# A change to a kernel

A Trainium2 kernel in Tile. Each change is traced through the code before it is run; then its result is given, and at the end why.

## The inputs

From the reference program:

~~~python
D_MODEL = 1024
BATCH = 1
SEQ = 2048
DEPTH = 1
DEC_BATCH = 8
DEC_SEQ = 4
PAST_LEN = 16384
PAGE_SIZE = 128
N_META = 16
S5_WIDTH = D_MODEL // 2
S5_GROUP = 16
S5_GROUPS = S5_WIDTH // S5_GROUP
S5_STATE = 64
GDN_HEADS = 4
GDN_DK = 128
GDN_DV = 128
GDN_KW = GDN_HEADS * GDN_DK
GDN_VW = GDN_HEADS * GDN_DV
QKV_W = 2 * GDN_KW + GDN_VW
CONV_W = 4
CHUNK = 64
D_FF = ((8 * D_MODEL + 3 * 256 - 1) // (3 * 256)) * 256
IN_W = S5_WIDTH + QKV_W + GDN_VW + 2 * GDN_HEADS + 2 * D_MODEL
EPS = 1e-6
kernel_name = "hybrid_s5_gated_deltanet_step"
F32 = jnp.float32
~~~

The reference program's inputs, by name, type and shape:

~~~text
x_prompt: float32 [1, 2048, 1024]
x_sample: float32 [8, 4, 1024]
state_s5_re: float32 [1, 8, 32, 64]
state_s5_im: float32 [1, 8, 32, 64]
state_gdn: float32 [1, 8, 4, 128, 128]
state_conv: float32 [1, 8, 3, 1536]
meta_tokens: float32 [16, 1024]
norm_mix_pre: float32 [1, 1024]
norm_mix_post: float32 [1, 1024]
norm_ffn_pre: float32 [1, 1024]
norm_ffn_post: float32 [1, 1024]
w_in: float32 [1, 1024, 4616]
s5_A_re: float32 [1, 32, 64]
s5_A_im: float32 [1, 32, 64]
s5_B_re: float32 [1, 32, 64, 16]
s5_B_im: float32 [1, 32, 64, 16]
s5_C_re: float32 [1, 32, 16, 64]
s5_C_im: float32 [1, 32, 16, 64]
s5_log_dt: float32 [1, 32]
s5_D: float32 [1, 512]
w_s5_glu_a: float32 [1, 512, 1024]
w_s5_glu_b: float32 [1, 512, 1024]
gdn_conv_w: float32 [1, 4, 1536]
gdn_A_log: float32 [1, 4]
gdn_dt_bias: float32 [1, 4]
gdn_norm: float32 [1, 128]
w_gdn_out: float32 [1, 512, 1024]
w_out: float32 [1, 1024, 1024]
w_ffn_gate: float32 [1, 1024, 2816]
w_ffn_up: float32 [1, 1024, 2816]
w_ffn_down: float32 [1, 2816, 1024]
~~~

## The kernel

This version passes the check below. Parts that the changes do not touch are left out, as marked.

~~~python
import math
from contextlib import ExitStack
import concourse.bass as bass
import concourse.tile as tile
from concourse import mybir
F32 = mybir.dt.float32
F32R = mybir.dt.float32r
I32 = mybir.dt.int32
BF16 = mybir.dt.bfloat16
AF = mybir.ActivationFunctionType
OP = mybir.AluOpType
PSUM = bass.MemoryType.PSUM
P = 128
D = 1024
NM = 16
SEQ = 2048
NB = 4
BLK = SEQ // NB
NSQ = 8
TS = 4
SMP = NSQ * TS
H = 4
FF = 2816
# ... lines 24 to 26 left out
NL = (NM + SEQ) // 8
UW = NL + 16
YW = NL + 8
SPC = 64
QW = SPC + SEQ
# ... lines 32 to 36 left out
PW = 560
CW = 592
def ap_of(t, off, dims):
    return bass.AP(tensor=t.tensor, offset=t.offset + off, ap=[list(d) for d in dims])
class Trunk:
    def __init__(self, ctx, tc, io, upto=99):
        self.ctx, self.tc, self.nc, self.io = ctx, tc, tc.nc, io
# ... lines 44 to 49 left out
    def pool(self, name, bufs, stack=None, **kw):
        return (stack or self.ctx).enter_context(self.tc.tile_pool(name=name, bufs=bufs, **kw))
    def c2(self, name):
        return self.cv.tile([P, CW], F32, tag="c2", bufs=self.nc2, name=name)
    def g2(self, name):
        return self.gd.tile([P, H, P], F32, tag="g2", bufs=8, name=name)
# ... lines 56 to 70 left out
    def exp(self, out, x, tag):
# ... lines 72 to 82 left out
        cs = [1.0 / math.factorial(i) for i in range(8)]
        v.tensor_scalar(n, r, cs[7], None, op0=OP.mult)
        for i in range(6, 0, -1):
            v.scalar_tensor_tensor(n, n, cs[i], r, op0=OP.add, op1=OP.mult)
# ... lines 87 to 93 stand in the diff
        for src, c0, c1, a in parts:
            dst = raw[:, c0:c1]
            if a:
                dst = dst.rearrange("p (a m) -> p a m", a=a)
# ... lines 98 to 106 stand in the diff
        kt = k // P
        return ap_of(w, c0, [[n, P], [P * n, kt], [1, m]])
    def mm3(self, ps, wh, wl, xh, xl, first, last):
        t = self.nc.tensor
        t.matmul(ps, wh, xh, start=first, stop=False)
        t.matmul(ps, wh, xl, start=False, stop=False)
        t.matmul(ps, wl, xh, start=False, stop=last)
    def constants(self):
# ... lines 115 to 123 stand in the diff
        nc.vector.tensor_scalar(self.ident, jp, 0.0, None, op0=OP.is_equal)
        self.triu = c.tile([P, P], F32, name="triu")
# ... lines 126 to 129 left out
        perm = self.small.tile([P, P], F32, tag="permn", bufs=1, name="permn")
        nc.vector.tensor_scalar(self.perm, jp, 64.0, None, op0=OP.is_equal)
        nc.vector.tensor_scalar(perm, jp, -64.0, None, op0=OP.is_equal)
# ... lines 133 to 144 stand in the diff
        nc.sync.dma_start(self.cw, ap_of(self.io["gdn_conv_w"], 0, [[1, P], [1536, 4], [P, 12]]))
        self.alog = c.tile([P, H], F32, name="alog")
        nc.sync.dma_start(self.alog, ap_of(self.io["gdn_A_log"], 0, [[0, P], [1, H]]))
        self.dtb = c.tile([P, H], F32, name="dtb")
        nc.sync.dma_start(self.dtb, ap_of(self.io["gdn_dt_bias"], 0, [[0, P], [1, H]]))
# ... lines 150 to 152 left out
    def load_tokens(self, b, meta):
        nc, io = self.nc, self.io
        xp, xs, mt = io["x_prompt"], io["x_sample"], io["meta_tokens"]
        for i in range(5 if b == 0 else 4):
            t = self.tm.tile([P, D], F32, tag="tm", name="xt")
            if meta and b == 0:
# ... lines 159 to 162 left out
                nc.sync.dma_start(t[n0:n1], ap_of(xp, (P * i - NM + n0) * D, [[D, n1 - n0], [1, D]]))
                if i == 4:
                    nc.sync.dma_start(t[NM:NM + SMP], xs)
                yield t, P if i < 4 else NM + SMP, P * i
            elif i < 4:
                nc.sync.dma_start(t, ap_of(xp, (BLK * b + P * i) * D, [[D, P], [1, D]]))
                yield t, P, P * i
            else:
                nc.sync.dma_start(t[0:SMP], xs)
                yield t, SMP, BLK
    def rstd_of(self, tiles, tag):
# ... lines 174 to 177 left out
        if any(r < P for _, r, _ in tiles):
            nc.vector.memset(ss, 1.0)
        for i, (t, r, _) in enumerate(tiles):
# ... lines 181 to 189 left out
            y = t if inplace else self.tm.tile([P, D], F32, tag="tm", name="xn")
            nc.vector.tensor_scalar(y[:r], t[:r], rs[:r, i:i + 1], None, op0=OP.mult)
            ys.append((y, r, c))
        c0 = tiles[0][2]
# ... lines 194 to 215 left out
    def proj(self, ps, wh, wl, xh, xl, m, c0, c1, kts=8, koff=0, first=True, last=True):
# ... lines 217 to 221 left out
    def p1_setup(self):
        nc, io = self.nc, self.io
        z = self.const.tile([P, 64], F32, name="zero")
        nc.vector.memset(z, 0.0)
        self.zero = z
        for m in range(4):
            for s, c in ((4, NL), (0, NL + 8)):
                nc.sync.dma_start(self.u_d[P * m:P * m + P, s:s + 4, c:c + 8],
                                  z[:, 0:32].rearrange("p (s n) -> p s n", s=4))
        for m in range(12):
            nc.sync.dma_start(ap_of(self.qkv_d, m * P * QW + NM, [[QW, P], [1, 16]]), z[:, 0:16])
        sts = []
        for i in range(2):
            st = self.tm.tile([P, D], F32, tag="tm", name="stc")[:24, :768]
            nc.sync.dma_start(st, io["state_conv"].rearrange("o b j w -> (o b j) w")[:, 768 * i:768 * i + 768])
            sts.append(st)
        self.stT = self.p1c.tile([P, 12, NSQ, 3], F32, name="stT")
        for m in range(12):
            ps = self.pt.tile([P, BLK], F32, tag="pt", name="pst")
            nc.tensor.transpose(ps[:, 0:24], sts[m // 6][:, m % 6 * P:(m % 6 + 1) * P], self.ident[:24, :24])
            nc.scalar.activation(self.stT[:, m].rearrange("p b j -> p (b j)"), ps[:, 0:24], AF.Copy)
        self.carry = [self.p1c.tile([P, 12, 3], F32, name=f"carry{i}") for i in range(2)]
        nc.vector.memset(self.carry[0], 0.0)
        self.cvo = self.p1c.tile([P, 12, 9, 3], F32, name="cvo")
    def colgroups(self, width):
        return [(0, width // 2), (width // 2, width)] if width > BLK else [(0, width)]
    def p1_u(self, b, m, xh, xl, w):
        nc = self.nc
        width = PW if b == 0 else BLK
# ... lines 251 to 253 left out
        for c0, c1 in self.colgroups(width):
            ps = self.pm.tile([P, BLK], F32, tag="pm", name="psu")[:, :c1 - c0]
# ... lines 256 to 267 left out
    def p1_qkv(self, b, m, xh, xl, w_):
        nc = self.nc
        width = PW if b == 0 else BLK
        np_ = NM + BLK if b == 0 else BLK
        raw = self.c2("raw")
# ... lines 273 to 277 left out
        for c0, c1 in self.colgroups(width):
            ps = self.pm.tile([P, BLK], F32, tag="pm", name="psq")[:, :c1 - c0]
# ... lines 280 to 312 left out
    def gdn_setup(self):
        nc, c = self.nc, self.const
        ii = c.tile([SPC, SPC], I32, name="ii")
        ip = c.tile([SPC, 1], I32, name="ip")
        idf = c.tile([SPC, SPC], F32, name="idf")
        idp = c.tile([SPC, 1], F32, name="idp")
        nc.gpsimd.iota(ii, pattern=[[1, SPC]], base=0, channel_multiplier=0)
        nc.gpsimd.iota(ip, pattern=[[0, 1]], base=0, channel_multiplier=1)
        for t, o, by_col in ((ii, idf, True), (ip, idp, False)):
            for a, sh in ((0, 4), (32, 2)):
                sl = (slice(None), slice(a, a + 32)) if by_col else (slice(a, a + 32), slice(None))
                nc.vector.tensor_scalar(t[sl], t[sl], sh, None, op0=OP.logical_shift_right)
            nc.vector.tensor_copy(o, t)
        self.seg = c.tile([SPC, SPC], F32, name="seg")
        nc.vector.tensor_scalar(self.seg, idf, idp[:, 0:1], None, op0=OP.is_equal)
        self.triu_s = c.tile([SPC, SPC], F32, name="triu_s")
        nc.vector.tensor_mul(self.triu_s, self.seg, self.triu[:SPC, :SPC])
        self.mlo_s = c.tile([SPC, SPC], F32, name="mlo_s")
        nc.vector.tensor_mul(self.mlo_s, self.seg, self.mlo[:SPC, :SPC])
        for nm in ("gc", "beta", "egc", "ekd", "egl", "c1", "cv_", "gg"):
            setattr(self, nm, c.tile([P, 17, H], F32, name="k_" + nm))
        self.egls = c.tile([P, NSQ, H], F32, name="egls")
        raw = c.tile([P, 8, 8], F32, name="abr")
        self.abh = c.tile([P, 64], F32R, name="abh")
        self.abl = c.tile([P, 64], F32R, name="abl")
        nc.sync.dma_start(raw, self.wcols(self.w_in, C_AB, 8))
        r = raw.rearrange("p a b -> p (a b)")
        nc.scalar.activation(self.abh, r, AF.Copy)
        nc.vector.tensor_sub(self.abl, r, self.abh.bitcast(F32))
        self.U = [self.gd.tile([P, H, P], F32, name=f"U{i}") for i in range(2)]
        self.T6 = [self.gd.tile([SPC, H, SPC], F32, name=f"T6{i}") for i in range(2)]
        for u in self.U + self.T6:
            nc.gpsimd.memset(u, 0.0)
        self.S = [self.gd.tile([P, H, P], F32, name=f"S{i}") for i in range(2)]
# ... lines 347 to 349 left out
    def p1_ab(self, b, xh, xl):
        nc, v = self.nc, self.nc.vector
        width = PW if b == 0 else BLK
        ab = self.c2("ab")[:8, :PW]
        for c0, c1 in self.colgroups(width):
            ps = self.pm.tile([P, BLK], F32, tag="pm", name="psa")[:8, :c1 - c0]
# ... lines 356 to 373 left out
        sl = slice(i0, i0 + n)
        sh = [P, 5, H]
# ... lines 376 to 385 left out
        cs = [2.0 / (2 * i + 1) for i in range(9)]
        v.tensor_scalar(pl, s2, cs[8], None, op0=OP.mult)
        for i in range(7, 0, -1):
            v.scalar_tensor_tensor(pl, pl, cs[i], s2, op0=OP.add, op1=OP.mult)
        v.scalar_tensor_tensor(pl, pl, cs[0], s, op0=OP.add, op1=OP.mult)
# ... lines 391 to 393 left out
        v.tensor_scalar(self.beta[:, sl], xa, 0.5, 0.5, op0=OP.mult, op1=OP.add)
# ... lines 395 to 401 left out
        if b == 0:
# ... lines 403 to 410 left out
            gs = self.small.tile([SPC, NSQ, H], F32, tag="gs", bufs=1, name="gs")
            v.tensor_tensor(gs, self.seg[:, 32:SPC:4, None].to_broadcast([SPC, NSQ, H]),
                            gg[:SPC, 0:1].to_broadcast([SPC, NSQ, H]), op=OP.mult)
            nc.tensor.matmul(pt[:, 384:416], self.ones[:SPC], gs.rearrange("p a b -> p (a b)"),
                             start=True, stop=True)
            ge = self.small.tile([P, 32], F32, tag="ge", bufs=1, name="ge")
# ... lines 417 to 420 left out
            nc.sync.dma_start(ap_of(self.gct_d, 0, [[P, H], [1, SPC]]), gt)
# ... lines 422 to 425 left out
        nc.sync.dma_start(ap_of(self.gct_d, (i0 + off) * H * P, [[P, m], [1, P]]), gt)
        v.tensor_sub(e, gl, self.gc[:, sl])
# ... lines 428 to 442 stand in the diff
        n = len(ch)
        i0 = ch[0][0]
        ssk = self.small.tile([P, 5, H], F32, tag="ssk", bufs=1, name="ssk")
        v.memset(ssk, 1.0)
        zs = []
# ... lines 448 to 454 stand in the diff
            dj = self.gd.tile([P, P], F32, tag="dj", bufs=1, name="dj")[:nt, :nt]
            for h in range(H):
                v.scalar_tensor_tensor(dj, ps[:, h], 1.0, self.ident[:nt, :nt], op0=OP.mult, op1=OP.mult,
                                       accum_out=ssk[:nt, i, h:h + 1])
            z = self.g2("Z")[:nt, :, :nt]
# ... lines 460 to 468 left out
            for h in range(H):
                v.scalar_tensor_tensor(z[:, h], z[:, h], rb[:nt, h:h + 1], msk, op0=OP.mult, op1=OP.mult)
            nc.sync.dma_start(ap_of(self.m_d, ci * P * H * P, [[H * P, nt], [P, H], [1, nt]]), z)
            yield
    def gdn_beta(self, chunks, v):
        nc = self.nc
        m = self.tm.tile([P, D], F32, tag="tm", name="bm").rearrange("p (a b) -> p a b", a=32)
        t = self.tm.tile([P, D], F32, tag="tm", name="bt").rearrange("p (a b) -> p a b", a=32)
        w = self.gd.tile([P, 256], F32, tag="bw", bufs=1, name="bw")
        np_ = 0
        for ci, nt, _ in chunks:
            for h in range(H):
                k = nt // 32
                nc.sync.dma_start(m[np_:np_ + k], ap_of(self.m_d, ci * P * H * P + h * P,
                                                        [[32 * H * P + 32, k], [H * P, 32], [1, 32]]))
                np_ += k
        yield
        v.tensor_scalar(t[:np_], m[:np_], -1.0, None, op0=OP.mult)
        v.memset(t[:np_].rearrange("p a b -> p (a b)")[:, 0:1024:33], 1.0)
        for j in range(1, 31):
            r = 31 - j
            wv = w[:np_, :r * j].rearrange("p (a b) -> p a b", a=r)
            v.tensor_tensor(wv, m[:np_, j + 1:, j:j + 1].to_broadcast([np_, r, j]),
                            t[:np_, j:j + 1, :j].to_broadcast([np_, r, j]), op=OP.mult)
            v.tensor_tensor(t[:np_, j + 1:, :j], t[:np_, j + 1:, :j], wv, op=OP.subtract)
            if j % 6 == 0:
                yield
        p0 = 0
        for ci, nt, _ in chunks:
            k = H * nt // 32
            if nt == P:
                nc.sync.dma_start(self.t_d[ci].rearrange("h k i j -> (h k) i j"), t[p0:p0 + k])
            else:
                for h in range(H):
# ... lines 503 to 523 stand in the diff
            for h in range(H):
                nc.tensor.matmul(px[a:a + 32, h, 0:32], M[a + 32:a + 64, h, a:a + 32], V[a + 32:a + 64, h],
                                 start=True, stop=True)
            v.tensor_copy(X[a:a + 32], px[a:a + 32, :, 0:32])
        po = self.gp.tile([P, H, P], F32, tag="gp", name="po")
        for h in range(H):
            for a in (0, 64):
                nc.tensor.matmul(po[a:a + 32, h, 0:32], T[a:a + 32, h], X[a:a + 32, h], start=True, stop=True)
            nc.tensor.matmul(po[32:64, h, 0:32], X[0:32, h], T[0:32, h], start=True, stop=True)
        T6 = self.T6[ci % 2]
        for a in (0, 64):
            nc.scalar.activation(U[a:a + 32, :, a + 32:a + 64], po[a:a + 32, :, 0:32], AF.Copy, scale=-1.0)
        nc.scalar.activation(T6[32:64, :, 0:32], po[32:64, :, 0:32], AF.Copy, scale=-1.0)
        for k in range(2):
            nc.gpsimd.tensor_copy(T6[32 * k:32 * k + 32, :, 32 * k:32 * k + 32], T[32 * k:32 * k + 32])
        px = self.gp.tile([P, H, P], F32, tag="gp", name="px")
        X2 = self.gd.tile([SPC, H, SPC], F32, tag="X2", bufs=1, name="X2")
        for h in range(H):
            nc.tensor.matmul(px[0:64, h, 0:64], M[64:128, h, 0:64], U[64:128, h, 64:128], start=True, stop=True)
        v.tensor_copy(X2, px[0:64, :, 0:64])
        po = self.gp.tile([P, H, P], F32, tag="gp", name="po")
        for h in range(H):
            nc.tensor.matmul(po[0:64, h, 0:64], T6[:, h], X2[:, h], start=True, stop=True)
        nc.scalar.activation(U[0:64, :, 64:128], po[0:64, :, 0:64], AF.Copy, scale=-1.0)
# ... lines 548 to 562 stand in the diff
        for h in range(H):
            nc.tensor.transpose(kp[:, h], x[:, 4 + h], self.ident)
        kd = self.g2("kd")[:n]
        v.tensor_tensor(kd, kp, self.bc(self.ekd, ci, n), op=OP.mult)
        vp = self.gp.tile([P, H, P], F32, tag="gp", name="vp")[:n]
        for h in range(H):
            nc.tensor.transpose(vp[:, h], xv[:, h], self.ident)
        vc = self.g2("vc")[:n]
        v.tensor_tensor(vc, vp, self.bc(self.cv_, ci, n), op=OP.mult)
        pq = self.gp.tile([P, H, P], F32, tag="gp", name="pq")[:n, :, :n]
        for h in range(H):
            nc.tensor.matmul(pq[:, h], x[:, 4 + h], x[:, h], start=True, stop=True)
        v.tensor_mul(e, pq, e)
        sq = self.g2("qsq")[:, :, :n]
        nc.scalar.activation(sq, x[:, 0:4], AF.Square)
        return x, U, kd, vc, e, sq
    def q_norm(self, sq, n):
        nc = self.nc
        pn = self.gp.tile([P, H, P], F32, tag="gp", name="pn")[:n, 0, 0:H]
        for h in range(H):
            nc.tensor.matmul(pn[:, h:h + 1], sq[:, h], self.ones[:, 0:1], start=True, stop=True)
        qn = self.small.tile([P, H], F32, tag="qn", bufs=2, name="qn")[:n]
        nc.vector.tensor_copy(qn, pn)
        return qn
    def o_out(self, o, sq, n, lo, hi, col):
# ... lines 588 to 591 left out
        j = self.gd.tile([P, P], F32, tag="oj", bufs=1, name="oj")
        r = slice(lo, hi)
        qn = self.q_norm(sq, n)
# ... lines 595 to 599 left out
        v.tensor_tensor(o[r], o[r], rs[r, :, None].to_broadcast([hi - lo, H, P]), op=OP.mult)
        pT = self.gp.tile([P, H, P], F32, tag="gp", name="pT")
        w = hi - lo
        for h in range(H):
            nc.tensor.transpose(pT[:, h, :w], o[r, h], self.ident[r, r])
        oT = self.g2("oT")
        nc.scalar.activation(oT[:, :, :w], pT[:, :, :w], AF.Copy)
# ... lines 607 to 613 stand in the diff
        for h in range(H):
            nc.tensor.matmul(pk[:, h], x[:, 4 + h], S[:, h], start=True, stop=True)
        r = self.g2("r")
        for h in range(H):
            v.scalar_tensor_tensor(r[:, h], pk[:, h], self.c1[:, ci, h:h + 1], vc[:, h], op0=OP.mult, op1=OP.add)
        pv = self.gp.tile([P, H, P], F32, tag="gp", name="pv")
        for h in range(H):
            nc.tensor.matmul(pv[:, h], U[:, h], r[:, h], start=True, stop=True)
        vt = self.g2("vt")
        nc.scalar.activation(vt, pv, AF.Copy)
        pS = self.gp.tile([P, H, P], F32, tag="gp", name="pS")
        for h in range(H):
            nc.tensor.matmul(pS[:, h], kd[:, h], vt[:, h], start=True, stop=True)
        for h in range(H):
            v.scalar_tensor_tensor(Sn[:, h], S[:, h], self.egl[:, ci, h:h + 1], pS[:, h], op0=OP.mult, op1=OP.add)
        o = self.g2("o")
        pq = self.gp.tile([P, H, P], F32, tag="gp", name="pqs")
        for h in range(H):
            nc.tensor.matmul(pq[:, h], x[:, h], S[:, h], start=True, stop=True)
        v.tensor_tensor(o, pq, self.bc(self.egc, ci, P), op=OP.mult)
        po = self.gp.tile([P, H, P], F32, tag="gp", name="pqv")
        for h in range(H):
            nc.tensor.matmul(po[:, h], qk[:, h], vt[:, h], start=True, stop=True)
        v.tensor_add(o, o, po)
        if ci == 16:
            nc.sync.dma_start(self.io["p_gdn"].rearrange("o b h k v -> k (o b h) v"), Sn)
        yield
# ... lines 641 to 654 stand in the diff
                nc.tensor.matmul(pk[:, h, 8 * q:8 * q + 8], s8[:, q], rhs, start=True, stop=True)
        ks = self.gd.tile([P, H, 2, 32], F32, tag="X2", bufs=1, name="ks")
# ... lines 657 to 659 left out
        pt = self.gp.tile([P, H, P], F32, tag="gp", name="pkt")
        po = self.gp.tile([P, H, P], F32, tag="gp", name="pqt")
# ... lines 662 to 664 left out
        r = self.g2("r")[:SPC]
        v.tensor_copy(r, vc)
        o = self.g2("o")
        for h in range(H):
            v.scalar_tensor_tensor(r[R, h], pt[R, h], self.c1[R, 0, h:h + 1], vc[R, h], op0=OP.mult, op1=OP.add)
        v.tensor_tensor(o[R], po[R], self.egc[R, 0, :, None].to_broadcast([32, H, P]), op=OP.mult)
        pv = self.gp.tile([P, H, P], F32, tag="gp", name="pv")[:SPC]
        for h in range(H):
            nc.tensor.matmul(pv[:, h], U[:SPC, h, :SPC], r[:, h], start=True, stop=True)
        vt = self.g2("vt")[:SPC]
        nc.scalar.activation(vt, pv, AF.Copy)
        pS = self.gp.tile([P, H, P], F32, tag="gp", name="pS")
        for h in range(H):
            nc.tensor.matmul(pS[:, h], kd[0:NM, h], vt[0:NM, h], start=True, stop=True)
        v.tensor_copy(self.S[0], pS)
        po = self.gp.tile([P, H, P], F32, tag="gp", name="pqv")
        for h in range(H):
            nc.tensor.matmul(po[:SPC, h], qk[:, h], vt[:, h], start=True, stop=True)
        v.tensor_add(o[R], o[R], po[R])
        for h in range(H):
# ... lines 685 to 692 stand in the diff
                                 vm[R, q0:q0 + 4].rearrange("p a b -> p (a b)"), start=True, stop=True)
                for q in range(q0, q0 + 4):
                    v.scalar_tensor_tensor(s8[:, q], s8[:, q], self.egls[:, q, h:h + 1], pS[:, q - q0],
                                           op0=OP.mult, op1=OP.add)
            nc.sync.dma_start(io["s_gdn"].rearrange("o b h k v -> (o h) k b v")[h], s8)
            yield
        yield
        self.o_out(o, sq, SPC, 32, SPC, SEQ)
    def s5_setup(self):
        nc, v, gp, io = self.nc, self.nc.vector, self.nc.gpsimd, self.io
        c = self.const
# ... lines 704 to 710 left out
        lr, li, dt, th, ld, mg, ar, ai, nr, t1, t2, t3 = [sm(i) for i in range(12)]
# ... lines 712 to 715 left out
        nc.sync.dma_start(ld, ap_of(io["s5_log_dt"], 0, [[0, P], [1, G]]))
        self.exp(dt, ld, "s5")
        v.tensor_mul(t1, lr, dt)
        self.exp(mg, t1, "s5")
        yield
# ... lines 721 to 737 left out
        lo, hi = slice(0, 64), slice(64, P)
# ... lines 739 to 748 left out
        gp.iota(ni, pattern=[[1, NL]], base=0, channel_multiplier=0)
        v.tensor_copy(nn, ni)
        yield
        for q0 in range(0, G // 2, 3):
            sets = []
            for q in range(q0, min(q0 + 3, G // 2)):
                cs = self.c2("rcs")[:, :2 * NL].rearrange("p (k n) -> p k n", k=2)
# ... lines 756 to 817 left out
        for hf in range(2):
# ... lines 819 to 850 left out
            for g0 in range(h0, h0 + 16, 4):
# ... lines 852 to 875 left out
                K = self.tm.tile([P, D], F32, tag="tm", name="s5k")[:16].rearrange("p (g k) -> p g k", g=4)
# ... lines 877 to 879 left out
                gp.tensor_tensor(dg, self.ident[:16, None, :16].to_broadcast([16, 4, 16]),
                                 ld[:16, gs, None].to_broadcast([16, 4, 16]), op=OP.mult)
# ... lines 882 to 885 left out
                yield
# ... lines 887 to 889 left out
                yield
# ... lines 891 to 895 left out
                Wo = self.tm.tile([P, D], F32, tag="tm", name="s5w").rearrange("p (g k m) -> p g k m", g=4, k=2)
# ... lines 897 to 901 left out
                yield
    def s5_states(self):
        nc, io = self.nc, self.io
        t = self.p1c.tile([P, 864], F32, name="s5h")
        f = lambda i: t[:, 256 * i:256 * i + 256].rearrange("p (b g) -> p b g", b=NSQ)
# ... lines 907 to 910 left out
        for i in range(2):
            r = self.c2("h0r")[:, :256]
            for k, a in enumerate((re, im, im, re)):
                nc.sync.dma_start(r[:, 64 * k:64 * k + 64], a[P * i:P * i + P])
            ps = self.pt.tile([P, BLK], F32, tag="pt", name="pst")
# ... lines 916 to 932 stand in the diff
        nc.tensor.matmul(pw2[:, :NL], wv[:, 1], U[:, :NL], start=True, stop=True)
        ab = self.c2("sab")
        a, b = ab[:, :NL], ab[:, NL:2 * NL]
        v.tensor_mul(a, pw[:, :NL], cs[:, 0])
        v.tensor_mul(b, pw2[:, :NL], cs[:, 1])
        v.tensor_copy(self.whs[:, :, g], pw[:, NL + 8:UW])
        gp.tensor_add(a, a, b)
        v.tensor_tensor_scan(b, self.rr[:, g:g + 1].to_broadcast([P, NL]), a, 0.0, op0=OP.mult, op1=OP.add)
        z = self.c2("z").rearrange("p (k n) -> p k n", k=2)
        gp.memset(z[:, :, 0:1], 0.0)
        v.tensor_mul(z[:, 0, 1:NL], b[:, :NL - 1], cs[:, 0, :NL - 1])
        gp.tensor_mul(z[:, 1, 1:NL], b[:, :NL - 1], cs[:, 1, :NL - 1])
# ... lines 945 to 950 stand in the diff
        nc.tensor.matmul(py[:, :NL], wv[:, 3], z[:, 1, :NL], start=False, stop=True)
        qy = self.c2("gqy")
        q, y = qy[:, :YW], qy[:, YW:2 * YW]
        k0 = math.sqrt(2.0 / math.pi)
        nc.scalar.activation(q, py, AF.Square)
        v.tensor_scalar(q, q, 0.044715 * k0, k0, op0=OP.mult, op1=OP.add)
        v.tensor_mul(q, py, q)
        nc.scalar.activation(q, q, AF.Tanh)
        v.scalar_tensor_tensor(y, q, 1.0, py, op0=OP.add, op1=OP.mult)
        nc.sync.dma_start(ap_of(self.y_d, g * 128 * YW, [[YW, 8], [8 * YW, 16], [1, YW]]), y)
    def s5_finish(self):
        nc, v, io = self.nc, self.nc.vector, self.io
        ps = self.pt.tile([P, BLK], F32, tag="pt", name="pst")
        nc.tensor.matmul(ps[:, 0:32], self.perm, self.glast, start=True, stop=True)
        hf = self.small.tile([P, 2, 32], F32, tag="s5hf", bufs=1, name="hf")
# ... lines 966 to 974 left out
        a4 = lambda t: t[:, None, :].to_broadcast([P, NSQ, 32])
# ... lines 976 to 989 left out
    def p1_gate(self, b, m, xh, xl, w):
        nc = self.nc
        z = m < 4
        width = PW if b == 0 else BLK
        t = self.c2("gt")
        for c0, c1 in self.colgroups(width):
            ps = self.pm.tile([P, BLK], F32, tag="pm", name="psg")[:, :c1 - c0]
# ... lines 997 to 1001 left out
        if b == 0:
            nc.sync.dma_start(ap_of(self.zg_d, r0, [[XW, P], [1, BLK]]), t[:, NM:NM + BLK])
            nc.sync.dma_start(ap_of(self.zg_d, r0 + SEQ, [[XW, P], [1, SMP]]), t[:, NM + BLK:PW])
        else:
            nc.sync.dma_start(ap_of(self.zg_d, r0 + b * BLK, [[XW, P], [1, BLK]]), t[:, :BLK])
    def load_cols(self, dst, src, row, b):
        nc = self.nc
        nc.sync.dma_start(dst[:, 0:BLK], ap_of(src, row * XW + b * BLK, [[XW, P], [1, BLK]]))
        if b == 0:
            nc.sync.dma_start(dst[:, BLK:BLK + SMP], ap_of(src, row * XW + SEQ, [[XW, P], [1, SMP]]))
    def split(self, x, hi, lo, scale):
        self.nc.scalar.activation(hi, x, AF.Copy, scale=scale)
        self.nc.vector.scalar_tensor_tensor(lo, x, scale, hi.bitcast(F32), op0=OP.mult, op1=OP.subtract)
    def pages(self, n):
        new = lambda nm: [self.pg.tile([P, 2, PW], F32R, tag="pg", name=nm) for _ in range(n)]
        return new("pgh"), new("pgl")
    def rows_out(self, hs, ls, acc, tiles, wu, first):
        nc = self.nc
        for (a, r, c0) in acc:
            for half in range(2):
                cs = slice(BLK * half, BLK * half + BLK)
                ps = self.pm.tile([P, BLK], F32, tag="pm", name="psr")[:r]
                n = len(wu)
                for k, (wh, wl) in enumerate(wu):
                    h, l = hs[:, k, c0:c0 + r], ls[:, k, c0:c0 + r]
                    nc.tensor.matmul(ps, h, wh[:, cs], start=k == 0, stop=False)
                    nc.tensor.matmul(ps, h, wl[:, cs], start=False, stop=False)
                    nc.tensor.matmul(ps, l, wh[:, cs], start=False, stop=k == n - 1)
                if first:
# ... lines 1031 to 1040 stand in the diff
            self.load_cols(o, self.on_d, h * P, b)
            self.load_cols(z, self.zg_d, h * P, b)
            v.scalar_tensor_tensor(o[:, :width], o[:, :width], self.g_gdn[:, 0:1], z[:, :width],
                                   op0=OP.mult, op1=OP.mult)
            self.split(o[:, :width], oh[h // 2][:, h % 2, :width], ol[h // 2][:, h % 2, :width], 0.5)
        sh, sl = self.pages(2)
        for m in range(4):
# ... lines 1048 to 1051 left out
            if b == 0:
                nc.sync.dma_start(y[:, BLK:BLK + SMP].rearrange("p (j n) -> p j n", j=4), rows[:, 0:4, NL:YW])
            for c0, c1, j in ((0, BLK, 8), (BLK, BLK + SMP, 4)):
                if c0 >= width:
                    continue
# ... lines 1057 to 1062 stand in the diff
        for part in range(4):
            ga = self.wload([(self.wcols(self.w_ga, part * 256, 256, 512), 0, 1024, 4)])
            gb = self.wload([(self.wcols(self.w_gb, part * 256, 256, 512), 0, 1024, 4)])
            go = self.wload([(self.wcols(self.w_go, part * 256, 256, 512), 0, 1024, 4)])
            mh = self.pg.tile([P, 2, PW], F32R, tag="pg", name="mh")
            ml = self.pg.tile([P, 2, PW], F32R, tag="pg", name="ml")
            for q in range(2):
                m = 2 * part + q
# ... lines 1071 to 1073 left out
                for c0, c1 in cgs:
# ... lines 1075 to 1077 left out
                        ps = self.pm.tile([P, BLK], F32, tag="pm", name=nm)[:, :w]
# ... lines 1079 to 1083 left out
                    psb = prod(gb, sh, sl, "psgb")
                    tg = self.c2("tg")[:, :w]
                    nc.scalar.activation(tg, psb, AF.Tanh, scale=0.5)
                    psa = prod(ga, sh, sl, "psga")
                    v.scalar_tensor_tensor(tg, tg, 1.0, psa, op0=OP.add, op1=OP.mult)
                    v.scalar_tensor_tensor(ta[:, cl], ta[:, cl], 1.0, tg, op0=OP.add, op1=OP.mult)
                    pso = prod(go, oh, ol, "psgo")
# ... lines 1091 to 1099 stand in the diff
                x = self.tm.tile([P, D], F32, tag="tm", name="xr")
                src = io["x_prompt"] if c < BLK else io["x_sample"]
                nc.sync.dma_start(x[:r], ap_of(src, (BLK * b + c) * D if c < BLK else 0, [[D, r], [1, D]]))
                v.scalar_tensor_tensor(a[:r], a[:r], rs[:r, i:i + 1], self.r_post[:r], op0=OP.mult, op1=OP.mult)
# ... lines 1104 to 1114 stand in the diff
                   self.pg.tile([P, 2, PW], F32R, tag="pg", name="hdl")) for _ in fs]
            for q in range(2):
                f0 = (2 * part + q) * P
                wg = self.wload([(self.wcols(self.w_fg, f0, P), 0, 1024, 8)])
                wu = self.wload([(self.wcols(self.w_fu, f0, P), 0, 1024, 8)])
                for (b, fh, fl, _), (hh, hl) in zip(fs, hs):
                    for c0, c1 in self.colgroups(BLK + SMP if b == 0 else BLK):
                        w = c1 - c0
                        psg = self.pm.tile([P, BLK], F32, tag="pm", name="psfg")[:, :w]
                        self.proj(psg, wg[0], wg[1], fh, fl, P, c0, c1)
                        psu = self.pm.tile([P, BLK], F32, tag="pm", name="psfu")[:, :w]
                        self.proj(psu, wu[0], wu[1], fh, fl, P, c0, c1)
                        t = self.c2("ft")[:, :w]
                        nc.scalar.activation(t, psg, AF.Tanh, scale=0.5)
# ... lines 1129 to 1138 stand in the diff
                    x = self.tm.tile([P, D], F32, tag="tm", name="x2")
                    nc.sync.dma_start(x[:r], self.x2_d[self.row(b, c):self.row(b, c) + r])
                    v.scalar_tensor_tensor(a[:r], a[:r], rs[:r, i:i + 1], self.r_fpost[:r], op0=OP.mult, op1=OP.mult)
                    nc.gpsimd.tensor_add(a[:r], a[:r], x[:r])
                    if c < BLK:
                        dst = ap_of(io["y_prompt"], (BLK * b + c) * D, [[D, r], [1, D]])
# ... lines 1145 to 1150 stand in the diff
            co = self.tm.tile([P, D], F32, tag="tm", name="co")[:27, :768]
            for m0 in range(6 * i, 6 * i + 6, 3):
# ... lines 1153 to 1157 left out
            cs = slice(768 * i, 768 * i + 768)
            nc.sync.dma_start(io["p_conv"].rearrange("o b j w -> (o b j) w")[:, cs], co[0:3])
            nc.sync.dma_start(io["s_conv"].rearrange("o b j w -> (o b j) w")[:, cs], co[3:27])
    def run(self):
        nc, io = self.nc, self.io
# ... lines 1163 to 1167 left out
        for nm, shape in (("m_d", (17, P, H, P)), ("t_d", (17, H, 4, 32, 32)), ("on_d", (512, XW)),
                          ("zg_d", (20 * P, XW)), ("tt_d", (G, P, P)), ("wv_d", (G, P, 4, P)),
                          ("cs_d", (G, 64, 2, NL)), ("y_d", (G * 16, 8, YW)), ("x2_d", (XW, D)),
                          ("u_d", (G * 16, 8, UW)), ("qkv_d", (1536, QW)), ("gct_d", (17, H, P))):
            setattr(self, nm, self.scratch(nm, shape))
# ... lines 1173 to 1179 stand in the diff
            self.pgb = self.pool("pgb", 8, ph)
            self.tm = self.pool("tm", 4, ph)
# ... lines 1182 to 1208 stand in the diff
        return t
    def step(self, q, n):
        while q and n > 0:
            try:
                next(q[0])
                n -= 1
            except StopIteration:
                q.pop(0)
    def drain(self, q):
        self.step(q, 1 << 30)
    def deltas(self, b):
        for ci, nt, c0 in self.chunks(b):
            yield from (self.gdn_special() if ci == 0 else self.gdn_chunk(ci, c0))
            yield
    def alphas(self, p):
        ch = []
        for b in (2 * p, 2 * p + 1):
            yield from self.gdn_alpha(b)
            ch += self.chunks(b)
        if p == 0:
            yield from self.gdn_beta(ch[:1], self.nc.gpsimd)
# ... lines 1230 to 1237 stand in the diff
        xs = {}
        for b, pool in ((2 * p, self.pga), (2 * p + 1, self.pgb)):
            w = BLK if b % 2 else PW
            new = lambda nm: [pool.tile([P, 2, w], F32R, tag="pg", name=nm) for _ in range(4)]
            hi, lo = new("hh"), new("hl")
# ... lines 1243 to 1248 stand in the diff
        gates = [("gate", m) for m in range(20)]
        units = (u if p else []) + units + qkv(0, 4) + qkv(8, 12) + gates + ([] if p else u)
        for i, (kind, m) in enumerate(units):
# ... lines 1252 to 1264 left out
            if kind == "u" and m == 3 and p:
                self.drain(self.qb)
                self.qb.append(self.s5_groups())
            if kind == "qkv" and m == 3:
                self.qa.append(self.alphas(p))
# ... lines 1270 to 1273 left out
            self.step(self.qa, 2)
            self.step(self.qb, 2)
INS = ["x_prompt", "x_sample", "state_s5_re", "state_s5_im", "state_gdn", "state_conv", "meta_tokens",
       "norm_mix_pre", "norm_mix_post", "norm_ffn_pre", "norm_ffn_post", "w_in",
# ... lines 1278 to 1285 left out
def trunk(tc, io, upto=99):
# ... lines 1287 to 1293 left out
    io, arrays = {}, {}
# ... lines 1295 to 1297 left out
        io[name] = nc.dram_tensor(name, a.shape, mybir.dt.from_np(a.dtype), kind="ExternalInput").ap()
    for name, shape in OUTS:
        io[name] = nc.dram_tensor(name, shape, F32, kind="ExternalOutput").ap()
# ... lines 1301 to 1304 left out
~~~

## The check

Each version is built for the chip and then run in the instruction-level simulator with its race detector on. The run must end, and the outputs must be finite and agree with the reference within bounds. A version can fail by a data race, a semaphore race, a deadlock, NaN or inf, wrong values, a read of memory that it has not written, or a refusal by the build. The simulator fills memory that was never written with NaN and refuses most reads of bytes that still belong to an earlier tile. Tile gives a tile its slot at its first write; tiles of one tag take their slots in the order in which the code first writes them, while other ready work may be reordered; a deadlock over slots is found when the kernel is built.

## Change 1, to the kernel above

~~~diff
--- before.py
+++ after.py
@@ -87,7 +87,7 @@
         v.scalar_tensor_tensor(out, n, 1.0, e.bitcast(F32), op0=OP.add, op1=OP.mult)
     def wload(self, parts, eng=0):
         nc = self.nc
-        raw = self.wp.tile([P, 1024], F32, tag="wr", bufs=2, name="wr")
+        raw = self.wp.tile([P, 1024], F32, tag="wr", bufs=self.wraw, name="wr")
         hi = self.wp.tile([P, 1024], F32R, tag="wh", bufs=self.wbufs, name="wh")
         lo = self.wp.tile([P, 1024], F32R, tag="wl", bufs=self.wbufs, name="wl")
         n = 0
@@ -98,9 +98,9 @@
             nc.sync.dma_start(dst, src)
             n = max(n, c1)
         nc.scalar.activation(hi[:, :n], raw[:, :n], AF.Copy)
-        self.wsub += 1
-        e = nc.gpsimd if self.wsub % 2 else nc.vector
-        e.tensor_sub(lo[:, :n], raw[:, :n], hi[:, :n].bitcast(F32))
+        c = n * 11 // 32
+        nc.gpsimd.tensor_sub(lo[:, :c], raw[:, :c], hi[:, :c].bitcast(F32))
+        nc.vector.tensor_sub(lo[:, c:n], raw[:, c:n], hi[:, c:n].bitcast(F32))
         return hi, lo
     def wcols(self, w, c0, m, k=D):
         n = w.shape[1]
@@ -115,9 +115,8 @@
         nc = self.nc
         c = self.const = self.pool("const", 1)
         self.small = self.pool("small", 2)
-        self.wp = self.pool("wp", 1)
-        self.wbufs = 3
-        self.wsub = 0
+        self.g_mix = c.tile([P, 8], F32, name="g_mix")
+        nc.sync.dma_start(self.g_mix, ap_of(self.io["norm_mix_pre"], 0, [[1, P], [P, 8]]))
         jp = c.tile([P, P], I32, name="jp")
         nc.gpsimd.iota(jp, pattern=[[1, P]], base=0, channel_multiplier=-1)
         self.ident = c.tile([P, P], F32, name="ident")
@@ -133,12 +132,13 @@
         nc.vector.tensor_sub(self.perm, self.perm, perm)
         self.ones = c.tile([P, P], F32, name="ones")
         nc.vector.memset(self.ones, 1.0)
+    def gains(self):
+        nc, c = self.nc, self.const
         def col(name, n):
             t = c.tile([P, n], F32, name="c_" + name)
             a = self.io[name]
             nc.sync.dma_start(t, ap_of(a, 0, [[1, P], [P, n]]))
             return t
-        self.g_mix = col("norm_mix_pre", 8)
         self.g_ffn = col("norm_ffn_pre", 8)
         self.g_gdn = col("gdn_norm", 1)
         self.cw = c.tile([P, 4, 12], F32, name="cw")
@@ -428,15 +428,16 @@
         self.exp(self.egl[:, sl], gl, "ab")
         self.exp(self.egc[:, sl], self.gc[:, sl], "ab")
         self.exp(self.ekd[:, sl], e, "ab")
-    def decay(self, ci, n, lower):
+    def decay_load(self, ci, n):
+        e = self.g2("E")[:n, :, :n]
+        self.nc.sync.dma_start(e, ap_of(self.gct_d, ci * H * P, [[0, n], [P, H], [1, n]]))
+        return e
+    def decay(self, e, ci, n, lower):
         nc = self.nc
-        e = self.g2("E")[:n, :, :n]
-        nc.sync.dma_start(e, ap_of(self.gct_d, ci * H * P, [[0, n], [P, H], [1, n]]))
         for h in range(H):
             nc.vector.tensor_scalar(e[:, h], e[:, h], self.gc[:n, ci, h:h + 1], 0.0,
                                     op0=OP.subtract, op1=OP.max if lower else OP.min)
         nc.scalar.activation(e, e, AF.Exp, scale=-1.0 if lower else 1.0)
-        return e
     def gdn_alpha(self, b):
         nc, v = self.nc, self.nc.vector
         ch = self.chunks(b)
@@ -448,7 +449,9 @@
         for i, (ci, nt, c0) in enumerate(ch):
             kT = self.g2("kTa")[:, :, :nt]
             nc.sync.dma_start(kT, ap_of(self.qkv_d, 512 * QW + c0, [[QW, P], [P * QW, H], [1, nt]]))
-            e = self.decay(ci, nt, True)
+            e = self.decay_load(ci, nt)
+            yield
+            self.decay(e, ci, nt, True)
             ps = self.gp.tile([P, H, P], F32, tag="gp", name="psk")[:nt, :, :nt]
             for h in range(H):
                 nc.tensor.matmul(ps[:, h], kT[:, h], kT[:, h], start=True, stop=True)
@@ -503,21 +506,32 @@
                     nc.sync.dma_start(self.t_d[ci, h, 0:2], t[p0 + 2 * h:p0 + 2 * h + 2])
             p0 += k
         yield
-    def gdn_gamma(self, ci):
+    def gdn_loads(self, ci, c0):
+        nc = self.nc
+        n = SPC if ci == 0 else P
+        T = self.gd.tile([P, H, 32], F32, tag="T32", bufs=2, name="T32")[:n]
+        nc.sync.dma_start(T, ap_of(self.t_d, ci * H * 4096, [[32, n], [4096, H], [1, 32]]))
+        M = None
+        if ci:
+            M = self.g2("M")
+            nc.sync.dma_start(M, self.m_d[ci])
+        e = self.decay_load(ci, n)
+        x = self.gd.tile([P, 8, P], F32, tag="kq", bufs=2, name="kq")[:, :, :n]
+        xv = self.g2("xv")[:, :, :n]
+        nc.sync.dma_start(x, ap_of(self.qkv_d, c0, [[QW, P], [P * QW, 8], [1, n]]))
+        nc.sync.dma_start(xv, ap_of(self.qkv_d, 1024 * QW + c0, [[QW, P], [P * QW, H], [1, n]]))
+        return T, M, e, x, xv
+    def gdn_gamma(self, ci, T, M):
         nc, v = self.nc, self.nc.vector
         n = SPC if ci == 0 else P
         nb = n // 32
         U = self.U[ci % 2]
-        T = self.gd.tile([P, H, 32], F32, tag="T32", bufs=1, name="T32")[:n]
         V = self.gd.tile([P, H, 32], F32, tag="U32", bufs=1, name="U32")[:n]
-        nc.sync.dma_start(T, ap_of(self.t_d, ci * H * 4096, [[32, n], [4096, H], [1, 32]]))
         v.transpose(V.rearrange("p a b -> p (a b)"), T.rearrange("p a b -> p (a b)"))
         for k in range(nb):
             nc.gpsimd.tensor_copy(U[32 * k:32 * k + 32, :, 32 * k:32 * k + 32], V[32 * k:32 * k + 32])
         if ci == 0:
             return U
-        M = self.g2("M")
-        nc.sync.dma_start(M, self.m_d[ci])
         px = self.gp.tile([P, H, P], F32, tag="gp", name="px")
         X = self.gd.tile([P, H, 32], F32, tag="X", bufs=1, name="X")
         for a in (0, 64):
@@ -548,15 +562,11 @@
         return U
     def bc(self, coef, ci, n):
         return coef[:n, ci, :, None].to_broadcast([n, H, P])
-    def gdn_prep(self, ci, c0):
+    def gdn_prep(self, ci, T, M, e, x, xv):
         nc, v = self.nc, self.nc.vector
         n = SPC if ci == 0 else P
-        x = self.gd.tile([P, 8, P], F32, tag="kq", bufs=2, name="kq")[:, :, :n]
-        xv = self.g2("xv")[:, :, :n]
-        nc.sync.dma_start(x, ap_of(self.qkv_d, c0, [[QW, P], [P * QW, 8], [1, n]]))
-        nc.sync.dma_start(xv, ap_of(self.qkv_d, 1024 * QW + c0, [[QW, P], [P * QW, H], [1, n]]))
-        U = self.gdn_gamma(ci)
-        e = self.decay(ci, n, False)
+        self.decay(e, ci, n, False)
+        U = self.gdn_gamma(ci, T, M)
         msk = (self.triu_s if ci == 0 else self.triu)[:, None, :].to_broadcast([n, H, n])
         nc.gpsimd.tensor_tensor(e, e, msk, op=OP.mult)
         kp = self.gp.tile([P, H, P], F32, tag="gp", name="kp")[:n]
@@ -607,7 +617,9 @@
         nc.sync.dma_start(ap_of(self.on_d, col, [[SEQ + SMP, P], [P * (SEQ + SMP), H], [1, w]]), oT[:, :, :w])
     def gdn_chunk(self, ci, c0):
         nc, v = self.nc, self.nc.vector
-        x, U, kd, vc, qk, sq = self.gdn_prep(ci, c0)
+        ld = self.gdn_loads(ci, c0)
+        yield
+        x, U, kd, vc, qk, sq = self.gdn_prep(ci, *ld)
         yield
         S, Sn = self.S[(ci + 1) % 2], self.S[ci % 2]
         pk = self.gp.tile([P, H, P], F32, tag="gp", name="pk")
@@ -641,14 +653,20 @@
         self.o_out(o, sq, P, 0, P, (ci - 1) * P)
     def gdn_special(self):
         nc, v, io = self.nc, self.nc.vector, self.io
-        x, U, kd, vc, qk, sq = self.gdn_prep(0, 0)
+        ld = self.gdn_loads(0, 0)
+        yield
+        x, U, kd, vc, qk, sq = self.gdn_prep(0, *ld)
         yield
         R = slice(32, SPC)
         pk = self.gp.tile([P, H, P], F32, tag="gp", name="pks")
-        for h in range(H):
-            s = self.tm.tile([P, D], F32, tag="tm", name="Ss")
-            s8 = s.rearrange("p (b d) -> p b d", b=NSQ)
+        def load_S(h):
+            s8 = self.tm.tile([P, D], F32, tag="tm", name="Ss").rearrange("p (b d) -> p b d", b=NSQ)
             nc.sync.dma_start(s8, io["state_gdn"].rearrange("o b h k v -> (o h) k b v")[h])
+            return s8
+        nxt = load_S(0)
+        for h in range(H):
+            s8, nxt = nxt, (load_S(h + 1) if h < H - 1 else None)
+            yield
             for q in range(NSQ):
                 c = 32 + 4 * q
                 rhs = x[:, h:h + 5:4, c:c + 4]
@@ -685,8 +703,7 @@
             vm = self.tm.tile([P, D], F32, tag="tm", name="vm").rearrange("p (q d) -> p q d", q=NSQ)
             v.tensor_tensor(vm[R], vt[R, h:h + 1].to_broadcast([32, NSQ, P]),
                             self.seg[R, 32:SPC:4, None].to_broadcast([32, NSQ, P]), op=OP.mult)
-            s8 = self.tm.tile([P, D], F32, tag="tm", name="Ss").rearrange("p (b d) -> p b d", b=NSQ)
-            nc.sync.dma_start(s8, io["state_gdn"].rearrange("o b h k v -> (o h) k b v")[h])
+            s8 = load_S(h)
             for q0 in (0, 4):
                 pS = self.gp.tile([P, H, P], F32, tag="gp", name="pSs")
                 nc.tensor.matmul(pS.rearrange("p a b -> p (a b)"), kd[R, h],
@@ -916,17 +933,20 @@
             for k in range(2):
                 nc.tensor.transpose(ps[:, P * k:P * k + P], r[:, P * k:P * k + P], self.ident)
                 nc.scalar.activation(t[:, 256 * k + P * i:256 * k + P * i + P], ps[:, P * k:P * k + P], AF.Copy)
-    def s5_group(self, g):
-        nc, v, gp = self.nc, self.nc.vector, self.nc.gpsimd
+    def s5_load(self, g):
+        nc = self.nc
         U = self.c2("U")[:, :UW]
         nc.sync.dma_start(U, ap_of(self.u_d, g * 128 * UW, [[UW, 8], [8 * UW, 16], [1, UW]]))
         wv = self.g2("wv")
         nc.sync.dma_start(wv, self.wv_d[g])
-        T = self.gd.tile([P, P], F32, tag="T", bufs=2, name="T")
+        T = self.gd.tile([P, P], F32, tag="T", bufs=3, name="T")
         nc.sync.dma_start(T, self.tt_d[g])
         cs = self.c2("cs")[:, :2 * NL].rearrange("p (k n) -> p k n", k=2)
         for k in range(2):
             nc.sync.dma_start(cs[64 * k:64 * k + 64], self.cs_d[g])
+        return U, wv, T, cs
+    def s5_state(self, g, U, wv, T, cs):
+        nc, v, gp = self.nc, self.nc.vector, self.nc.gpsimd
         pw = self.gp.tile([P, BLK], F32, tag="gp", name="pw")
         nc.tensor.matmul(pw[:, :UW], wv[:, 0], U, start=True, stop=True)
         pw2 = self.gp.tile([P, BLK], F32, tag="gp", name="pw2")
@@ -945,6 +965,9 @@
         gp.tensor_copy(z[:, 0, NL:YW], self.h0[:, :, g])
         gp.tensor_copy(self.glast[:, g:g + 1], b[:, NL - 1:NL])
         gp.tensor_copy(self.clast[:, :, g:g + 1], cs[:, :, NL - 1:NL])
+        return z
+    def s5_out(self, g, U, wv, T, z):
+        nc, v = self.nc, self.nc.vector
         py = self.gp.tile([P, BLK], F32, tag="gp", name="py")[:, :YW]
         nc.tensor.matmul(py, T, U[:, :YW], start=True, stop=False)
         nc.tensor.matmul(py, wv[:, 2], z[:, 0, :YW], start=False, stop=False)
@@ -1031,10 +1054,9 @@
                     nc.scalar.activation(a[:r, cs], ps, AF.Copy)
                 else:
                     nc.vector.tensor_add(a[:r, cs], a[:r, cs], ps)
-    def p2_mix(self, b):
-        nc, v, io = self.nc, self.nc.vector, self.io
+    def p2_prep(self, b):
+        nc, v = self.nc, self.nc.vector
         width = BLK + SMP if b == 0 else BLK
-        cgs = self.colgroups(width)
         oh, ol = self.pages(2)
         for h in range(H):
             o, z = self.c2("on"), self.c2("zz")
@@ -1057,6 +1079,12 @@
                 vw = lambda t: t.rearrange("p (n j) -> p n j", j=j)
                 self.split(y[:, c0:c1].rearrange("p (j n) -> p n j", j=j),
                            vw(sh[m // 2][:, m % 2, c0:c1]), vw(sl[m // 2][:, m % 2, c0:c1]), 0.5)
+        return oh, ol, sh, sl
+    def p2_mix(self, b, prep, tail, nxt):
+        nc, v, io = self.nc, self.nc.vector, self.io
+        oh, ol, sh, sl = prep
+        width = BLK + SMP if b == 0 else BLK
+        cgs = self.colgroups(width)
         acc = [(self.tm.tile([P, D], F32, tag="tm", name="acc"), P, P * i) for i in range(4)]
         if b == 0:
             acc.append((self.tm.tile([P, D], F32, tag="tm", name="acc"), SMP, BLK))
@@ -1091,9 +1119,15 @@
                     v.scalar_tensor_tensor(tb[:, cl], tb[:, cl], 1.0, pso, op0=OP.add, op1=OP.mult)
                     v.scalar_tensor_tensor(tb[:, cl], tb[:, cl], 2.0, ta[:, cl], op0=OP.mult, op1=OP.add)
                     self.split(tb[:, cl], mh[:, q, cl], ml[:, q, cl], 0.25)
+            self.step(tail, 1)
+            if part == 2 and nxt is not None:
+                prep = self.p2_prep(nxt)
             wu = [self.wload([(ap_of(self.w_o, (2 * part + q) * P * D, [[D, P], [1, D]]), 0, D, 0)]) for q in range(2)]
             self.rows_out(mh, ml, acc, None, wu, part == 0)
-        fh, fl = self.pages(4)
+            self.step(tail, 1)
+        return acc, prep
+    def p2_tail(self, b, acc, fh, fl):
+        nc, v, io = self.nc, self.nc.vector, self.io
         for grp in self.pairs(acc):
             rs = self.rstd_of(grp, "m")
             for i, (a, r, c) in enumerate(grp):
@@ -1104,11 +1138,12 @@
                 nc.gpsimd.tensor_add(a[:r], a[:r], x[:r])
                 nc.sync.dma_start(self.x2_d[self.row(b, c):self.row(b, c) + r], a[:r])
             self.to_features(grp, self.g_ffn, fh, fl, False)
-        return fh, fl, [(r, c) for _, r, c in acc]
+            yield
     def row(self, b, c):
         return BLK * b + c if c < BLK else SEQ
-    def p2_ffn(self, fs):
+    def p2_ffn(self, fs, tail, nxt):
         nc, v, io = self.nc, self.nc.vector, self.io
+        prep = None
         accs = [[(self.tm.tile([P, D], F32, tag="tm", name="facc"), r, c) for r, c in tl] for _, _, _, tl in fs]
         for part in range(FF // 256):
             hs = [(self.pg.tile([P, 2, PW], F32R, tag="pg", name="hdh"),
@@ -1129,10 +1164,16 @@
                         v.scalar_tensor_tensor(t, t, 1.0, psg, op0=OP.add, op1=OP.mult)
                         v.tensor_mul(t, t, psu)
                         self.split(t, hh[:, q, c0:c1], hl[:, q, c0:c1], 0.5)
+                    self.drain(tail)
+            if part == FF // 256 - 1 and nxt is not None:
+                prep = self.p2_prep(nxt)
             wd = [self.wload([(ap_of(self.w_fd, (2 * part + q) * P * D, [[D, P], [1, D]]), 0, D, 0)]) for q in range(2)]
             for (hh, hl), acc in zip(hs, accs):
                 self.rows_out(hh, hl, acc, None, wd, part == 0)
-        for (b, _, _, _), acc in zip(fs, accs):
+        return prep, self.p2_end([f[0] for f in fs], accs)
+    def p2_end(self, bs, accs):
+        nc, v, io = self.nc, self.nc.vector, self.io
+        for b, acc in zip(bs, accs):
             for grp in self.pairs(acc):
                 rs = self.rstd_of(grp, "f")
                 for i, (a, r, c) in enumerate(grp):
@@ -1145,6 +1186,7 @@
                     else:
                         dst = ap_of(io["y_sample"], 0, [[D, r], [1, D]])
                     nc.sync.dma_start(dst, a[:r])
+                yield
     def conv_out(self):
         nc, io = self.nc, self.io
         for i in range(2):
@@ -1173,7 +1215,8 @@
         self.pt = self.pool("pt", 1, space=PSUM)
         self.constants()
         with ExitStack() as ph:
-            self.nc2 = 9
+            self.nc2, self.wbufs, self.wraw = 11, 2, 2
+            self.wp = self.pool("wp", 1, ph)
             self.gd = self.pool("gd", 1, ph)
             self.p1c = self.pool("p1c", 1, ph)
             self.pga = self.pool("pga", 8, ph)
@@ -1182,27 +1225,33 @@
             self.cv = self.pool("cv", 2, ph)
             self.pm = self.pool("pm", 4, ph, space=PSUM)
             self.gp = self.pool("gp", 3, ph, space=PSUM)
-            self.p1_setup()
-            self.gdn_setup()
             self.qa, self.qb = [], [self.s5_setup()]
             for p in range(2):
                 self.p1(p)
             self.drain(self.qb)
             self.drain(self.qa)
         with ExitStack() as ph:
-            self.nc2 = 7
+            self.nc2, self.wbufs, self.wraw = 7, 3, 2
             kw = dict(reuse_waits="tile")
+            self.wp = self.pool("wp2", 1, ph, **kw)
             rows = self.pool("rows", 1, ph, **kw)
             self.tm = self.pool("tm2", 10, ph, **kw)
             self.cv = self.pool("cv2", 2, ph, **kw)
             self.pg = self.pool("pg", 20, ph, **kw)
             self.pm = self.pool("pm2", 7, ph, space=PSUM, **kw)
             self.r_post, self.r_fpost = [self.row_gain(rows, n) for n in ("norm_mix_post", "norm_ffn_post")]
+            prep, tail = self.p2_prep(0), []
             for p in range(2):
                 fs = []
                 for b in (2 * p, 2 * p + 1):
-                    fs.append((b, *self.p2_mix(b)))
-                self.p2_ffn(fs)
+                    acc, prep = self.p2_mix(b, prep, tail, b + 1 if b % 2 == 0 else None)
+                    self.drain(tail)
+                    fh, fl = self.pages(4)
+                    fs.append((b, fh, fl, [(r, c) for _, r, c in acc]))
+                    tail.append(self.p2_tail(b, acc, fh, fl))
+                prep, end = self.p2_ffn(fs, tail, 2 if p == 0 else None)
+                tail.append(end)
+            self.drain(tail)
     def row_gain(self, pool, name):
         t = pool.tile([P, D], F32, name="r_" + name)
         self.nc.sync.dma_start(t, ap_of(self.io[name], 0, [[0, P], [1, D]]))
@@ -1230,8 +1279,16 @@
         yield from self.gdn_beta([c for c in ch if c[0]], self.nc.vector)
     def s5_groups(self):
         self.s5_states()
-        for g in range(32):
-            self.s5_group(g)
+        ld, late = self.s5_load(0), None
+        yield
+        for g in range(33):
+            cur = ld
+            if g < 31:
+                ld = self.s5_load(g + 1)
+            z = self.s5_state(g, *cur) if g < 32 else None
+            if late:
+                self.s5_out(*late)
+            late = (g, *cur[:3], z)
             yield
         self.s5_finish()
     def p1(self, p):
@@ -1243,6 +1300,10 @@
             for grp in self.pairs(self.load_tokens(b, True)):
                 self.to_features(grp, self.g_mix, hi, lo, True)
             xs[b] = hi, lo
+            if b == 0:
+                self.gains()
+                self.p1_setup()
+                self.gdn_setup()
         u = [("u", m) for m in range(4)]
         qkv = lambda a, e: [("qkv", m) for m in range(a, e)]
         units = qkv(4, 8) + [("ab", 0)]
~~~

### Trace

**Step 1. The diff in order.**
- `wload`: `wr` takes `self.wraw` bufs. The residual is split at `c = n*11//32`, GpSimd below and Vector above.
- `constants`/`gains`: `g_mix` loads early; `g_ffn`, `g_gdn`, `cw` and later constants move to `gains`, called in `p1` at b == 0.
- `decay`: its DMA moves to `decay_load`; `gdn_alpha` yields between the two.
- `gdn_loads`: T32 (bufs 2), M, E, kq and xv load one yield early.
- `gdn_special`: `load_S` prefetches an `Ss` tile, with a yield per head.
- S5: `s5_group` becomes `s5_load`, `s5_state`, `s5_out`; tag T gets 3 bufs.
- Phase 2: `p2_prep`, `p2_tail` and `p2_end` are separated from mix and FFN; tails run inside a following mix or FFN, the last `p2_end` at the end of `run`.
- `run`: `nc2` 11, `wbufs` 2 then 3, `wp` per phase. `tm2` has 10 bufs and `pg` 20.

**Step 2. Weight split.** For n = 1024, c = 352: GpSimd writes `lo[:, :352]`, Vector writes `lo[:, 352:1024]`. The ranges are disjoint and complete, all operands are in SBUF, and both readers follow the Activation write of `hi` through tracked accesses. The split is legal.

**Step 3. Names moved.** Is any gain read before `gains()`? `to_features(grp, self.g_mix, ...)` for block 0 precedes it and uses only `g_mix`, loaded in `constants`. `p1_setup` and `gdn_setup` then run before the projection units. `cw` and `dtb` belong to those units. Uses in omitted lines cannot be checked.

**Step 4. S5 pipeline.** Trip g = 0: `cur = ld(0)`, load 1, state 0, `late = 0`. Trip 1: load 2, state 1, out 0. At that point T tiles 0, 1 and 2 exist, which is 3 of 3. Trip 31 loads nothing. At trip 32 `cur` is still group 31, no state runs, and `s5_out(31)` runs. All 32 outputs are made once.

For `c2`, at a yield the holders are late U, late z, next U and next cs: 4. The next trip adds U, cs, sab and z, making 8, and gqy makes 9 of 11 at most. Printed lines hold no excess here.

**Step 5. g2 (8 bufs).** Across a yield S5 holds two `wv`. The chunk holds E, M and xv after its loads, then E, kd, vc and sq after prep. Adding r gives 5 + 2 = 7; vt comes once vc's reads are traced. No cycle follows from these counts.

**Step 6. PE and decay order.** `self.decay(e, ...)` now writes E in place after a tracked DMA. `gct_d` is written in `p1_ab`, and the load's trace position within the generator remains after it. The prefetched M and T are read from `m_d` and `t_d` once `gdn_beta` has been traced, since `qa` is served from its head. The full queueing of deltas is in omitted lines.

**Step 7. pg in phase 2 (20 bufs).** `pages(n)` makes 2n tiles. In mix(0), prep(0) holds 8, prep(1) adds 8 at part 2, and mh/ml of two parts add 4: 20. In mix(1), feature pages of block 0 take 8, prep(1) 8, mh/ml 4: 20. In the FFN two blocks' features are 16 and the hidden pages 4: 20. `prep(2)` at part 10 waits for feature pages whose last readers are already traced. The tag fits.

Are block 1's features written before the FFN reads them? `self.drain(tail)` stands after block 0's column loop at q = 0 and before block 1's first `proj`. That order closes it.

**Step 8. tm, mix(0) to FFN(0) (10 bufs).** `acc` of block 0 holds 5. In mix(1), the first `self.step(tail, 1)` handles one group: xr comes and goes, and xn tiles go to features. Three old acc remain and 4 new ones are written: 7, leaving 3 for the next xr and xn. Then `tail` is drained. In FFN(0), the tail of block 1 drains before `rows_out`, so its 4 acc are finished. `facc` is then 5 + 4 = 9 of 10.

**Step 9. tm, FFN(0) to mix(2).** The old code ended each FFN by storing all `facc` before the next mix. Now `p2_ffn` returns the unstarted generator `self.p2_end(...)`, and `tail.append(end)` is followed directly by `p2_mix(2, ...)`. Nine `facc` are live with readers still to come.

In mix(2), part 0, the first `self.step(tail, 1)` runs one group of `p2_end`, up to its `yield`. `x2` takes slot 10 and is released after the add, and two `facc` are stored. Seven `facc` remain, so 3 slots are free.

Next comes `self.rows_out(mh, ml, acc, None, wu, part == 0)`. With `first` true it makes the first writes of block 2's acc tiles, which number 4. Three get slots and the fourth needs an eleventh.

Who could free one? Only the second group of `p2_end`, traced by the `self.step(tail, 1)` after `rows_out`. Its adds need `x = self.tm.tile(..., name="x2")`, a tile of the same tag whose first write comes later in the code than that of the fourth acc. Tiles of one tag get slots in that order, so x2 waits for acc 4, acc 4 waits for a facc release, and that release waits for x2.

**Step 10. Does the unseen `pairs` rescue this?** Its lines are left out. If the first group held 3 tiles, 6 `facc` plus 4 acc fill all 10 slots. The next `x2` then has none, because acc stays live through part 3 and its own tail. The cycle remains. Only a first group of 4 or more would avoid it, which the name contradicts. `reuse_waits="tile"` adds no slot to the 10.

**Step 11. Remaining: tm in phase 1 (4 bufs).** `gdn_special` holds up to two `Ss` across yields, while other tm users hold tiles too. The omitted yields prevent a total; an excess would be the same kind of fault.

**Step 12. Weighing.** Arithmetic, page counts, S5 rotation and feature order close. The count 7 + 4 > 10 in tag `tm` at mix(2) is fixed by trace order, so it does not depend on the schedule, and slot deadlocks are found at build before any value is computed. The forecast is a deadlock.

Verdict before the run: it deadlocks (chance of passing: 6 in 100).

### Result

The version deadlocked.

~~~text
DeadlockException: Deadlock detected!
Tile acc_22234 (needed by I-22461, InstActivation from kernel.py::1054) is waiting for a slot of tag 'tm' of pool 'tm2' (bufs=10); all of that tag's slots are held by acc_22231, acc_22232, acc_22233, facc_16198, facc_16199, facc_16200, facc_16201, facc_16202, facc_16203, facc_16204.
Tile wh_23273 (needed by I-23276, InstActivation from kernel.py::100) is waiting for a slot of tag 'wh' (without tag= or offset=, a tile's tag is its name) of pool 'wp2' (bufs=3); all of that tag's slots are held by wh_23176, wh_23183, wh_23266.
Tile wr_23484 (needed by I-23487, InstDMACopy from kernel.py::98) is waiting for a slot of tag 'wr' (without tag= or offset=, a tile's tag is its name) of pool 'wp2' (bufs=2); all of that tag's slots are held by wr_23272, wr_23279.
Tile psr_23245 (needed by I-23246, InstMatmult from kernel.py::1050) is waiting for a slot of tag 'pm' of pool 'pm2' (bufs=7); all of that tag's slots are held by psr_22454, psr_22462, psr_22715, psr_22723, psr_23034, psr_23042, psr_23237.
If the tiles on a line above must be live at the same time, raise bufs= for their tag or give some of them another tag.
  line 1362, in kernel: with tile.TileContext(nc) as tc:
~~~

## Trying a fix

Step 9 of the trace found this fault. In pool `tm2` with bufs=10, tag `tm` is held by `acc_22231` to `acc_22233` and seven facc, `facc_16198` to `facc_16204`, when `acc_22234` asks at line 1054. The waits on `wh`, `wr` and `pm` likely follow from it.

~~~diff
--- before.py
+++ after.py
@@ -1120,5 +1120,5 @@
                     v.scalar_tensor_tensor(tb[:, cl], tb[:, cl], 2.0, ta[:, cl], op0=OP.mult, op1=OP.add)
                     self.split(tb[:, cl], mh[:, q, cl], ml[:, q, cl], 0.25)
-            self.step(tail, 1)
+            self.step(tail, 2 if part == 0 else 1)
             if part == 2 and nxt is not None:
                 prep = self.p2_prep(nxt)
~~~

Two groups of `p2_end` now finish before the first writes of block 2's acc. With pairs of two, 9 - 4 = 5 facc and 4 acc hold 9 slots, and the tenth serves each later `x2` in turn. In mix(1) the earlier second group only lowers the count. The risk is a `tm` tile in the left-out lines of `rstd_of` that stays live beside `x2`, or a second fault so far hidden. Chance of passing: 83 in 100.

The patched version passed the check.

The run confirms that tracing two groups before the first acc writes breaks the cycle; the patched version was not run on a chip. The patch cures the fault. It moves the trace of one group ahead of part 0's `rows_out`, in mix(1) and mix(3) too, although step 8 counts only 7 of 10 in mix(1). A `self.step(tail, 1)` after `tail.append(end)` in place of the patch would confine the move to `p2_end`, but it was not run. The forecast rests on left-out lines for `pairs` and `rstd_of`.

## Why change 1 failed

The rule is that tiles of one tag get slots in the order of their first writes, so a release that needs a later tile of the same tag cannot make room for an earlier one. It comes from the stated behaviour of Tile. The unchanged kernel was protected because `p2_ffn` stored every `facc` before it returned.

On a chip. The build stops while the instructions are being ordered, so no program exists and nothing reaches a chip.

The trace in hindsight. Steps 9 and 10 decided it, and both hold. Step 9 took a group of two and step 10 inferred it from the name, because `pairs` is left out; the seven `facc` in the message agree with it. Steps 3, 6 and 11 rested partly on omitted lines. Step 11 left open an excess of `tm` in phase 1. The patched version keeps those phase 1 lines and passes, so that doubt closes. The pass also shows no slot excess in the tags that steps 4, 5 and 7 counted.

To carry over. When an epilogue is deferred into the next stage as a generator, count the tiles of its tag still live at the next stage's first writes. Check that their releases, and any scratch tile those releases need, are traced before the tag runs out.
